# A change to a kernel

A Trainium2 kernel in raw Bass. Each change is traced through the code before it is run; then its result is given, and at the end why.

## The inputs

From the reference program:

~~~python
D_MODEL = 1024
BATCH = 1
SEQ = 512
DEPTH = 1
CHUNK = 64
HEAD_DIM = 64
N_HEADS_FOX = 8
N_HEADS_CHUNK = 8
WIDTH_FOX = N_HEADS_FOX * HEAD_DIM
WIDTH_CHUNK = N_HEADS_CHUNK * HEAD_DIM
LEFT_CHUNKS = 8
BAND_CHUNKS = LEFT_CHUNKS + 1
REL_CLIP = 128
Q_BLOCK = 128
D_FF = 2816
CONV_WIDTH = 3
LN_EPS = 1e-5
N_MOD = 6
PROJ_SIZES = (WIDTH_FOX, WIDTH_FOX, WIDTH_FOX, N_HEADS_FOX,
              WIDTH_CHUNK, WIDTH_CHUNK, WIDTH_CHUNK, D_MODEL, D_MODEL)
PROJ_COLS = sum(PROJ_SIZES)
DEPTH_2 = 2
N_MIXERS = 2
N_META = 16
N_HEADS = 16
QK_NOPE_DIM = 64
QK_ROPE_DIM = 32
QK_HEAD_DIM = QK_NOPE_DIM + QK_ROPE_DIM
V_HEAD_DIM = 64
Q_LORA_RANK = 384
KV_LORA_RANK = 256
ROPE_THETA = 10000.0
POOL_WINDOWS = (2, 4, 8, 16)
N_POOL_GROUPS = len(POOL_WINDOWS)
POOL_GROUP_DIM = D_MODEL // N_POOL_GROUPS
NORM_EPS = 1e-6
N_MLA_LAYERS = len(range(0, DEPTH_2, N_MIXERS))
N_POOL_LAYERS = DEPTH_2 - N_MLA_LAYERS
_drawn_inputs = setup_inputs
def setup_inputs(seed=0):
    out = dict(first_inputs(seed))
    for name, value in second_inputs(seed + 1).items():
        if name != "x":
            out[name + "_2"] = value
    return out
def setup_inputs(seed=0):
    import zlib
    import numpy as np
    out = dict(_drawn_inputs(seed))
    spreads = {}
    factors = {'rel_bias': 2.98, 'conv_b': 5.038, 'b_ada': 2.886, 'ffn_conv_b_2': 5.217}
    for name, (base, spread) in spreads.items():
        noise = np.random.default_rng([zlib.crc32(name.encode()), seed]).standard_normal(out[name].shape)
        drawn = base * np.exp(spread * noise) if base else spread * noise
        out[name] = __import__('jax').numpy.asarray(drawn.astype(out[name].dtype))
    for name, factor in factors.items():
        out[name] = (out[name] * factor).astype(out[name].dtype)
    return out
~~~

## The kernel

This version passes the check below. Parts that the changes do not touch are left out, as marked.

~~~python
from contextlib import ExitStack
import concourse.bass as bass
from concourse import mybir
P = 128
D = 1024
KD = D // P
S1 = 512
META = 16
S2 = S1 + META
H1 = 8
H2 = 16
FF = 2816
KF = FF // P
# ... lines 14 to 19 left out
BLK = 1024
# ... lines 21 to 43 left out
BATCH = {
# ... lines 45 to 52 left out
NB = {name: b for name, b, _ in STAGES}
CLASSIC = 3
FAST = 11 - CLASSIC
WIN0 = BLK0["up_a"] + NB["up_a"] * CLASSIC
QUAD = 256
# ... lines 58 to 65 left out
TAIL0 = {name: sum(n for _, n in list(TAILS.values())[:j]) for name, j in TAIL_N.items()}
def tiles_in(name, k, before=None):
    return sum(1 for n, _, p in BATCH[name][:before] for j in range(n) if (p + j) % 4 == k)
for _name, _b, _t in STAGES:
    FULL0[_name], FREE0[_name] = _f, list(_u)
    _f += sum(n - 1 for n, _, _ in BATCH[_name]) * (1 if _name in NORMS1 else TAILS.get(_name, (TOLD.get(_name, _t),))[0])
# ... lines 72 to 85 left out
PAIRS1 = 8
NQ1 = S1 // QB
STEPS1 = PAIRS1 * NQ1
FOX1 = PAIRS1 // 2
# ... lines 90 to 98 left out
for _name, _w in [("c", 8), ("b_ada", 48), ("ln1_g", 8), ("ln1_b", 8), ("ln2_g", 8), ("ln2_b", 8),
# ... lines 100 to 102 left out
                  ("cnt", 64), ("conv", 3 * 4 * 2 * KF)]:
# ... lines 104 to 112 left out
def program(nc, xT, meta, stream, ada, vecs, consts, rel, rope, yT):
    with ExitStack() as ctx:
        def sb(name, cols, dt=F32):
            return ctx.enter_context(nc.sbuf_tensor(name, [P, cols], dt))
        def region(*tensors):
            with ExitStack() as over:
                return [over.enter_context(nc.sbuf_tensor(n, [P, c], dt)) for n, c, dt in tensors]
        def sem(name):
            return ctx.enter_context(nc.semaphore(name))
        X = sb("X", KD * S2)
        w_raw = sb("w_raw", RING * BLK)
        w_hi = sb("w_hi", RING * BLK, F32R)
        w_lo = sb("w_lo", RING * BLK, F32R)
# ... lines 126 to 138 left out
        (lnw_r,) = region(("lnw_r", 2 * 8 * KD + WIDE1, F32R))
# ... lines 140 to 142 left out
        (m_out,) = region(("m_out", KD * S2, F32))
        V2, kr = region(("V2", 5 * V_TILE, F32), ("kr", S2, F32))
        (_, sqx) = region(("over_H_hi", KD * S2, F32), ("sqx", KD * S2, F32))
        (ada1_w,) = region(("ada1_w", KD * D, F32))
        H_hi = sb("H_hi", KD * S2, F32R)
        H_lo = sb("H_lo", KD * S2, F32R)
        (_, QK, XC, ada_w, ada_acc) = region(
            ("shift", SHIFT, F32), ("QK", 16 * S1, F32), ("XC", KD * S2, F32), ("ada_w", KD * D, F32),
            ("ada_acc", D, F32))
        (_, _, V_all, rel_raw, rel_hi, rel_lo, q_hi, q_lo, k_hi, k_lo, PT1, ON1, _, sel_bf, F_bf, F_tmp) = region(
            ("shift_", SHIFT, F32), ("over_QK", 16 * S1, F32), ("V_all", NQ1 * H1 * 2 * V_HEAD + 63, F32), ("rel_raw", 2 * 256, F32), ("rel_hi", 2 * 2 * 256, F32R), ("rel_lo", 2 * 2 * 256, F32R),
            ("q_hi", S1, F32R), ("q_lo", S1, F32R), ("k_hi", 2 * S1, F32R), ("k_lo", 2 * S1, F32R),
            ("PT1", 2 * 2 * S1, F32), ("ON1", 8 * P, F32), ("free_", 897, F32), ("sel_bf", 8 * P, BF16), ("F_bf", S1, BF16),
            ("F_tmp", S1, BF16))
        (O_split, mg_hi, mg_lo, gate, acc) = region(
            ("O_split", SHIFT + 16 * S1, F32R), ("mg_hi", KD * S1, F32R), ("mg_lo", KD * S1, F32R),
            ("gate", 4 * S1, F32), ("acc", 4 * S1, F32))
        mid_hi, mid_lo = region(("mid_hi", KF * S2, F32R), ("mid_lo", KF * S2, F32R))
# ... lines 161 to 168 stand in the diff
        (Q2, K2, c_hi, c_lo, cos_t, sin_t) = region(
            ("Q2", H2 * S2, F32), ("K2", KD * S2, F32), ("c_hi", 5 * S2 + C_PAD, F32R),
            ("c_lo", 5 * S2 + C_PAD, F32R), ("cos_t", S2, F32), ("sin_t", S2, F32))
        (_, _, PT2, O2, _, q2_hi, q2_lo, k2_hi, k2_lo) = region(
            ("over_Q2", H2 * S2, F32), ("over_K2", KD * S2, F32), ("PT2", 2 * 4 * S2, F32), ("O2", S2, F32),
            ("over_c", 2560 - S2, F32), ("q2_hi", 2 * S2, F32R), ("q2_lo", 2 * S2, F32R),
            ("k2_hi", 2 * S2, F32R), ("k2_lo", 2 * S2, F32R))
        (_, P2) = region(("below_P2", (H2 + 2 * KD + 1) * S2, F32), ("P2", 3 * S2, F32))
        (OQ_lo, OK_hi) = region(("OQ_lo", H2 * S2 - SHIFT, F32R), ("OK_hi", SHIFT + KD * S2, F32R))
        (_, up_w_hi, up_w_lo) = region(("over_wo", (H2 + KD) * S2, F32), ("up_w_hi", RING * BLK, F32R),
                                       ("up_w_lo", RING * BLK, F32R))
        (_, up1_w_hi, up1_w_lo) = region(("shift1", SHIFT, F32), ("up1_w_hi", RING * BLK, F32R),
                                         ("up1_w_lo", RING * BLK, F32R))
        (_, dq_w_hi, _, dq_w_lo) = region(
            ("over_Q2_head", 5 * S2, F32), ("dq_w_hi", RING * BLK, F32R),
            ("over_K2_tail", (H2 + KD - 5) * S2 - RING * BLK, F32), ("dq_w_lo", RING * BLK, F32R))
        own_room = {"up_a": (up1_w_hi, up1_w_lo), "up_b": (up_w_hi, up_w_lo), "dqkv": (dq_w_hi, dq_w_lo)}
        z_all, band_w = region(("z_all", 5 * D, F32), ("band_w", 4 * P, F32))
        (_, bands) = region(("over_mid", 2 * KF * S2, F32), ("bands", 3 * BAND, F32))
        (_, pool_w) = region(("over_mid_hi", KF * S2, F32), ("pool_w", 2 * BLK, F32))
        PS = ctx.enter_context(nc.psum_tensor("PS", [P, 4, 2 * 512], F32))
        w_in = [sem(f"w_in{i}") for i in range(RING)]
        w_hi_ok, w_lo_ok = sem("w_hi_ok"), sem("w_lo_ok")
# ... lines 192 to 223 left out
        rel_in, rel_ok, rh_ok, rl_ok = sem("rel_in"), sem("rel_ok"), sem("rh_ok"), sem("rl_ok")
# ... lines 225 to 244 left out
        ln2_ok, r02_ok, rs2_ok = halves("ln2_ok"), halves("r02_ok"), halves("rs2_ok")
        wm_ok, xh_ok, sqx_ok = halves("wm_ok"), halves("xh_ok"), halves("sqx_ok")
        th_ok, hi_ok, hh_ok = halves("th_ok"), halves("hi_ok"), halves("hh_ok")
        band_ok, zt_ok, zh_ok, zl_ok = (sem(x) for x in ("band_ok", "zt_ok", "zh_ok", "zl_ok"))
        y1_a, tl1_ok, dg1_ok, row1_ok, rc1_ok, c1_ok = (
            sem(x) for x in ("y1_a", "tl1_ok", "dg1_ok", "row1_ok", "rc1_ok", "c1_ok"))
        sq1_ok, z1_ok, xp1_ok, t1_ok, hi1_ok, hh1_ok = (
            sem(x) for x in ("sq1_ok", "z1_ok", "xp1_ok", "t1_ok", "hi1_ok", "hh1_ok"))
        stat1_ok = halves("stat1_ok")
        s1_in, s1_sum, s3_sum = sem("s1_in"), sem("s1_sum"), sem("s3_sum")
        s2_ok = sem("s2_ok")
        fast_c, C_0 = pv1_done, STEPS1
        fast_hi, fast_lo, W_0 = kh_ok, kl_ok, PAIRS1
        fast_m, MID_0 = ot1_full, PAIRS1
        e_ok, c_ok, E_0 = pt1_act, pt1_dve, STEPS1
        df_ok, dh_ok, dl_ok, D_0 = on1_ok, qh_ok, ql_ok, STEPS1
        def fast_slot(q):
            return (WIN0 + q) % RING
        def fast_part(t, q):
            o = fast_slot(q) * BLK
            return t[:, o:o + BLK]
        def raw_part(x):
            o = (WIN0 + x) % RING * BLK
            return w_raw[:, o:o + BLK]
# ... lines 269 to 276 stand in the diff
            elif p == 3:
                eng.wait_ge(s1_sum, 16 * (f + 1))
            elif p == 4:
                eng.wait_ge(s3_sum, 16 * (f + 1))
            else:
                eng.wait_ge(s2_ok, 2 * f + (1 if p == 2 else 2))
        def wait_hi(eng, f, p):
            if p < 3:
                eng.wait_ge(fast_hi, W_0 + 3 * f + p + 1)
            else:
                eng.wait_ge(w_hi_ok, WIN0 + 4 * f + (p - 3) + 1)
        def wait_lo(eng, f, p):
            if p in (2, 3, 5):
                eng.wait_ge(fast_lo, W_0 + 3 * f + {2: 1, 3: 2, 5: 3}[p])
            else:
                eng.wait_ge(w_lo_ok, WIN0 + 4 * f + {0: 1, 1: 2, 4: 3, 6: 4}[p] + RING)
        def wait_product(eng, f, p, c):
            if c == 0:
                eng.wait_ge(fast_c, C_0 + 7 * f + p + 1)
            elif p < 3:
                eng.wait_ge(fast_m, MID_0 + 3 * f + p + 1)
            else:
                eng.wait_ge(w_used, WIN0 + 4 * f + (p - 3) + 1 + RING)
        def wait_slot(eng, q):
            if q < RING:
                eng.wait_ge(w_used, WIN0 - RING + q + 1 + RING)
            else:
                wait_product(eng, (q - RING) // 7, (q - RING) % 7, 1)
        def acc_of(f, c, part):
            o = QUAD * part
            return PS[:, 2 * (f % 2) + c, o:o + QUAD]
        def fast_u(f, m):
            return PS[:, 2 * (f % 2) + m % 2, 512 * (m // 2):512 * (m // 2) + 512]
        def e_buf(kind, c):
            if kind == 5:
                return e5[:, c * QUAD:(c + 1) * QUAD]
            o = QUAD * (2 * c + kind - 1)
            return w_e[:, o:o + QUAD]
        def quadrants(n, i, j):
            return stream[n:n + 4, :, j * 512 + i * QUAD:j * 512 + (i + 1) * QUAD].rearrange("a p c -> p a c")
        def quad_out(t):
            return t.rearrange("p (a c) -> p a c", a=4)
        def wait_own_room_read(eng):
            eng.wait_ge(w_used, BLK0["up_a"] + NB["up_a"] + RING)
# ... lines 321 to 426 left out
        def wait_tile(eng, name, bi, i, g=0):
            n, end, _ = BATCH[name][bi]
# ... lines 429 to 521 left out
        def k_raw1(p):
            o = (p // FOX1) * 8 + 4 + p % FOX1
# ... lines 524 to 553 left out
        def o_split1(p, lo):
            o = SHIFT + ((p // FOX1) * 8 + 4 * lo + p % FOX1) * S1
# ... lines 556 to 558 left out
        def _(sp):
            for k in range(KD):
                sp.dma_start(X[:, k * S2 + META:(k + 1) * S2], xT[k]).then_inc(x_in[k], 16)
            def load_w(n, slot, at=None):
                if at is None:
                    at = n if n > BLK0["forget"] else (n + 1) % (BLK0["forget"] + 1)
                sp.wait_ge(w_lo_ok, n + 1)
                sp.dma_start(w_raw[:, slot * BLK:(slot + 1) * BLK],
                             stream[ds(at, 1)].rearrange("a p c -> p (a c)")).then_inc(w_in[slot], 16)
            def load_ada(n, slot):
                if isinstance(n, int) and n < KD:
                    pass
                elif isinstance(n, int) and n < 2 * KD:
                    sp.wait_ge(x_in[slot], 16)
                    sp.dma_start(ada1_w[:, slot * D:(slot + 1) * D],
                                 ada[ds(n, 1)].rearrange("a p c -> p (a c)")).then_inc(x_in[slot], 16)
                    return
                elif isinstance(n, int) and n < 3 * KD:
                    c, k = divmod(n - 2 * KD, KD)
                    if k in ADA_PE:
                        sp.wait_ge(ada_pe, c * len(ADA_PE) + ADA_PE.index(k) + 1)
                    else:
                        sp.wait_ge(ada_used, c * ADA_DVE + k + 1)
                else:
                    sp.wait_ge(ada_used, n + (2 * ADA_DVE - 3 * KD + 1))
                sp.dma_start(ada_w[:, slot * D:(slot + 1) * D],
# ... lines 585 to 590 left out
            sp.dma_start(X[:, :].rearrange("p (k t) -> p k t", k=KD)[:, :, 0:META],
# ... lines 592 to 597 left out
            with sp.Fori(0, 2) as g:
# ... lines 599 to 613 left out
                load_w(n, n % 4)
            turns = (WIN0 - n1) // 4
            with sp.Fori(0, turns) as g:
                for j in range(4):
                    load_w(g * 4 + (n1 + j), (n1 + j) % RING, g * 4 + (n1 + j))
            for n in range(n1 + 4 * turns, WIN0):
# ... lines 620 to 634 stand in the diff
            for f in range(FAST):
                load_fast(f)
            n1 = BLK0["down_a"]
            for x in range(2):
                sp.wait_ge(s2_ok, 2 * (FAST - 1) + x + 1)
                load_w(n1 + x, (n1 + x) % RING)
            n1 += 2
            turns = (NBLK - n1) // 4
            with sp.Fori(0, turns) as g:
# ... lines 644 to 647 left out
            for s in range(2):
                a, b = max(META, HALVES[s][0]), HALVES[s][1]
                for k in (0, 1, 5, 2, 3, 6, 4, 7) if s else range(KD):
                    if s and k >= LAST_DVE:
                        sp.wait_ge(pieces_ok, (3, 5, 6)[k - LAST_DVE])
                    else:
                        sp.wait_ge(xh_ok[s], TAIL_N["down_c"] * KD + k + 1)
                    sp.dma_start(yT[k][:, a - META:b - META], X[:, k * S2 + a:k * S2 + b]).then_inc(out_done, 16)
            sp.wait_ge(out_done, 2 * 16 * KD)
        @block.tensor
        def _(pe):
# ... lines 659 to 676 left out
            def batch(name, bi, g, n, blocks, tiles, kks, cols, x, T, h_ready=None, between=None, place=None,
                      between_at=0, begin_tile=None):
                done = 0
                for bi_, b in enumerate(blocks):
                    slot = (BLK0[name] + b) % RING
                    kk = kks[bi_] if isinstance(kks, tuple) else kks
                    pe.wait_ge(w_lo_ok, n + (b + 1 + RING))
                    for m in range(tiles):
# ... lines 685 to 691 left out
                        for k in range(kk):
# ... lines 693 to 696 left out
                            last = mm3(PS[:, (BATCH[name][bi][2] + m) % 4, :], wtile(w_hi, slot, k, m, cols),
                                       wtile(w_lo, slot, k, m, cols), xh, xl, spans(T, name), bi_ == 0 and k == 0,
# ... lines 699 to 727 left out
            def attention1():
                def scores(n):
# ... lines 730 to 733 left out
                    if p >= FOX1:
                        pe.wait_ge(rl_ok, p - FOX1 + 1)
# ... lines 736 to 904 left out
            pe.wait_ge(w_hi_ok, 1)
# ... lines 906 to 919 left out
            with pe.Fori(0, 2) as g:
                for b in range(4):
                    slot = (BLK0["v"] + b) % RING
                    pe.wait_ge(w_lo_ok, g * 4 + (BLK0["v"] + b + 1 + RING))
# ... lines 924 to 944 left out
            with pe.Fori(0, 2) as g:
                n = g * 12 + BLK0["merge"]
                batch("merge", 0, g, n, range(0, 4), 4, 2, 4, hx(S1), S1)
                pe.wait_ge(o1_lo, FOX1)
                batch("merge", 1, g, n, range(4, 6), 4, 2, 4, ox("fox"), S1)
                batch("merge", 2, g, n, range(6, 10), 4, 2, 4, hx(S1), S1)
                pe.wait_ge(o1_lo, PAIRS1)
# ... lines 952 to 959 left out
            def w_ready(n):
                pe.wait_ge(w_lo_ok, n + 1 + RING)
# ... lines 962 to 1260 left out
            def pool_tiles0():
                for k in range(KD):
                    if k % 4 == 0:
                        pe.wait_ge(w_hi_ok, BLK0["pool"] + k // 4 + 1)
# ... lines 1265 to 1352 left out
            def product(f, p):
                q = 7 * f + p
                wait_lo(pe, f, p)
                if f == 0 and p in (2, 3, 4, 6):
                    pe.wait_ge(dl_ok, D_0 + {2: 1, 3: 2, 4: 3, 6: 4}[p])
# ... lines 1358 to 1390 left out
            def begin_down_a(m):
                if m >= 2:
                    pe.wait_ge(free[m - 2], FREE0["down_a"][m - 2] + 1)
# ... lines 1394 to 1403 left out
            for g in range(2):
                for b in range(4):
# ... lines 1406 to 1409 left out
                    pe.wait_ge(w_lo_ok, g * 4 + (BLK0["uq"] + b + 1 + RING))
# ... lines 1411 to 1423 left out
            for b in range(2):
                slot = (BLK0["uk"] + b) % RING
                pe.wait_ge(w_lo_ok, BLK0["uk"] + b + 1 + RING)
# ... lines 1427 to 1435 left out
            for b in range(2):
                slot = (BLK0["uv"] + b) % RING
                pe.wait_ge(w_lo_ok, BLK0["uv"] + b + 1 + RING)
# ... lines 1439 to 1482 left out
        def _(gp):
            gp.sem_inc(w_lo_ok, RING)
            gp.sem_inc(fin_ok, 2)
            def lower(n, slot):
                gp.wait_ge(w_hi_ok, n + 1)
                o = slice(slot * BLK, (slot + 1) * BLK)
                gp.tensor_tensor(w_lo[:, o], w_raw[:, o], w_hi[:, o].bitcast(F32), ALU.subtract)\
                  .then_inc(w_lo_ok, 1)
            def lower_pieces(name, a=0, b=RING):
                for n in range(BLK0[name] + a, BLK0[name] + b):
                    gp.wait_ge(w_hi_ok, n + 1)
# ... lines 1494 to 1496 left out
                    ins.then_inc(w_lo_ok, 1)
            def lower_ahead(name):
                hi, lo = own_room[name]
                for n in range(BLK0[name], BLK0[name] + RING):
                    gp.wait_ge(w_hi_ok, n + 1)
                    o = slice(n % RING * BLK, (n % RING + 1) * BLK)
                    gp.tensor_tensor(lo[:, o], w_raw[:, o], hi[:, o].bitcast(F32), ALU.subtract).then_inc(w_lo_ok, 1)
            def lower1(l):
                for k in POOL_LOWERS:
# ... lines 1506 to 1508 left out
                    gp.tensor_tensor(h1(H_lo, k, 0), h1(work, k % 2, 0), h1(H_hi, k, 0).bitcast(F32), ALU.subtract)\
# ... lines 1510 to 1521 left out
            def lower_heads1():
                def split_q(p, i):
# ... lines 1524 to 1529 left out
                    gp.tensor_tensor(q_lo[:, o], q_raw1(p, i), q_hi[:, o].bitcast(F32), ALU.subtract)\
                      .then_inc(ql_ok, 1)
                def split_k(p):
# ... lines 1533 to 1537 left out
                    gp.tensor_tensor(k_part1(k_lo, p), k_raw1(p), k_part1(k_hi, p).bitcast(F32), ALU.subtract)\
                      .then_inc(kl_ok, 1)
                def split_rel(p):
                    gp.wait_ge(rel_ok, 2 * (p - FOX1) + 2)
                    if p >= FOX1 + 2:
                        gp.wait_ge(s1_full, NQ1 * (p - 1))
                    gp.tensor_copy(rel_part1(rel_hi, p), rel_raw[:, :]).then_inc(rh_ok, 1)
                    gp.wait_ge(rh_ok, p - FOX1 + 1)
                    gp.tensor_tensor(rel_part1(rel_lo, p), rel_raw[:, :], rel_part1(rel_hi, p).bitcast(F32),
                                     ALU.subtract).then_inc(rl_ok, 1)
# ... lines 1548 to 1551 left out
                for p in range(1, PAIRS1):
                    split_k(p)
                    split_q(p, 0)
                    if p >= FOX1:
# ... lines 1556 to 1558 left out
            def lower_doubled(n):
                slot = n % RING
                gp.wait_ge(w_hi_ok, n + 1)
                parts = zip(doubled(w_lo, n, slot), doubled(w_raw, n, slot), doubled(w_hi, n, slot))
                for i, ((lo, _), (_, raw), (hi, _)) in enumerate(parts):
                    ins = gp.tensor_tensor(lo, raw, hi.bitcast(F32), ALU.subtract)
                    if i == 3:
                        ins.then_inc(w_lo_ok, 1)
            def lower_qk2(p, par):
                for j, name in enumerate(("q", "k")):
# ... lines 1569 to 1571 left out
                    gp.tensor_tensor(head_part(name, par, 0), head_raw(name, p, par),
                                     head_part(name, par, 1).bitcast(F32), ALU.subtract).then_inc(stg_lo, 1)
                gp.wait_ge(stg_lo, p * 4 + (2 * par + 2))
            def finish_o2(p, late):
# ... lines 1576 to 1581 left out
                gp.tensor_tensor(O2[:, c], twice2[:, c], half2[:, c], ALU.subtract).then_inc(fin_ok, 1)
            def lower_o2(p):
                gp.wait_ge(o_hi, p + 2)
                gp.tensor_tensor(OQ_lo[:, ds(p * (2 * S2), S2)], O2[:, :],
                                 OK_hi[:, ds(p * S2 + SHIFT, S2)].bitcast(F32), ALU.subtract).then_inc(o_lo, 1)
# ... lines 1587 to 1589 left out
            gp.wait_ge(h_ok, 4)
            lower_blocks(2, BLK0["merge"])
            lower_heads1()
            lower_blocks(BLK0["merge"] + RING, BLK0["up_a"])
            lower_ahead("up_a")
            lower1(0)
            lower_blocks(BLK0["up_a"] + RING, WIN0)
# ... lines 1597 to 1619 stand in the diff
                    fast_lower(f + 1, 0)
                    fast_lower(f + 1, 1)
            lower_blocks(BLK0["down_a"], BLK0["dqkv"])
            lower_ahead("dqkv")
            lower1(1)
            lower_blocks(BLK0["dqkv"] + RING, BLK0["uq"])
# ... lines 1626 to 1628 left out
            gp.wait_ge(w_lo_ok, BLK0["wo"] + RING)
            for par, rows in enumerate(TURNED):
                gp.wait_ge(rope_hi, par + 1)
                gp.tensor_tensor(k2_lo[rows, par * S2:(par + 1) * S2], kr[rows, :],
                                 k2_hi[rows, par * S2:(par + 1) * S2].bitcast(F32), ALU.subtract)\
# ... lines 1634 to 1636 left out
            gp.wait_ge(w_lo_ok, BLK0["wo"] + 2 + RING)
# ... lines 1638 to 1664 left out
            gp.wait_ge(w_lo_ok, BLK0["pool"] + RING)
            gp.wait_ge(w_hi_ok, BLK0["pool"] + 2)
            gp.sem_inc(w_lo_ok, 2)
# ... lines 1668 to 1685 left out
        def _(act_):
# ... lines 1687 to 1689 left out
            def log_and_exp():
                act_.preload_act_table_set("natural_log_exp_and_others")
            def copy(out, in_, scale=1.0):
                return act_.activation(out, in_, ACT.Copy, scale=scale)
            def upper(name, b, g=0):
                n = BLK0[name] + b
                slot = n % RING
                per = NB[name]
                act_.wait_ge(w_in[slot], g * (16 * per // RING) + 16 * (n // RING + 1))
                act_.wait_ge(w_used, g * per + (n + 1))
                if isinstance(g, int) and BLK0["uq"] <= n + g * per < BLK0["uk"]:
                    for i, ((out, _), (_, raw)) in enumerate(zip(doubled(w_hi, n, slot), doubled(w_raw, n, slot))):
                        ins = copy(out, raw)
                        if i == 3:
                            ins.then_inc(w_hi_ok, 1)
                else:
                    o = slice(slot * BLK, (slot + 1) * BLK)
                    copy(w_hi[:, o], w_raw[:, o]).then_inc(w_hi_ok, 1)
            def stage(name, g=0, take=None, done=0):
                b = RING + done
                for bi, (_, end, _) in enumerate(BATCH[name]):
                    while b < end + RING:
                        upper(name, b, g)
# ... lines 1713 to 1745 left out
            def take_first(name):
# ... lines 1747 to 1749 left out
                def take(_):
                    for m in range(4):
                        wait_tile(act_, name, 0, m)
                        tile = full_row(m_out, m, name)
                        copy(tile, PS[:, m, COL2 + FIRST.get(name, 0):COL2 + S2]).then_inc(out_sem(name, 0, m), 1)
# ... lines 1755 to 1759 left out
            def upper_ahead(before, name, i, used=1):
# ... lines 1761 to 1765 left out
                copy(own_room[name][0][:, o], w_raw[:, o]).then_inc(w_hi_ok, 1)
# ... lines 1767 to 1771 left out
            def take_half(name, s, tiles=range(4)):
                if s == 0:
                    act_.wait_ge(sum4_ok, cnt_["four"])
                for i in tiles:
# ... lines 1776 to 1778 left out
                    copy(hf(m_out, i + 4, s, name), psum_half(i, s, name), gain).then_inc(free[i] if s else mo_a, 1)
# ... lines 1780 to 1790 left out
            def round_h(s, base, k):
                act_.wait_ge(th_ok[s], base + k + 1)
                copy(hf(H_hi, k, s), hf(work, k % 2, s)).then_inc(hi_ok[s], 1)
            def grow_pool(b):
# ... lines 1795 to 1801 left out
                ins.then_inc(w_hi_ok, 1)
            def upper_over_pool(b):
# ... lines 1804 to 1808 left out
                copy(w_hi[:, o], w_raw[:, o]).then_inc(w_hi_ok, 1)
# ... lines 1810 to 1814 left out
            def take_z(i):
# ... lines 1816 to 1820 left out
                copy(z_tile(i)[0:tn], PS[0:tn, z_psum(i), :], zroot(i)[0:tn]).then_inc(zh_ok, 1)
# ... lines 1822 to 1825 left out
            def take_out(m):
                copy(hf(m_out, m, 1), pool_ps(m, 1), v1("pool_scale", m)).then_inc(free[m % 4], 1)
            def split(n, T, hi, scale=None, shift=None):
                for k in range(n):
# ... lines 1830 to 1836 left out
                    copy(hi(k), ht(work, k % 2, T)).then_inc(t_hi, 1)
            def round_q1(p, i):
                copy(q_hi[:, i * QB:(i + 1) * QB], q_raw1(p, i)).then_inc(qh_ok, 1)
            def round_k1(p):
                copy(k_part1(k_hi, p), k_raw1(p)).then_inc(kh_ok, 1)
            def load_rel1(p):
                if p > FOX1:
                    act_.wait_ge(rl_ok, p - FOX1)
                h = 2 * (p - FOX1)
                act_.dma_start(rel_raw[:, :].rearrange("p (h c) -> p h c", h=2),
                               rel[h:h + 2].rearrange("h p c -> p h c")).then_inc(rel_in, 16)
            def attention1():
# ... lines 1849 to 1855 left out
                def weights(n):
# ... lines 1857 to 1859 left out
                    copy(pt_part1(n, 0), pt_psum1(n, 0)).then_inc(pt1_act, 1)
                def take_out(p):
                    act_.wait_ge(ot1_full, p + 1)
                    copy(o_split1(p, 0), o_turned1()).then_inc(o1_hi, 1)
                for n in range(STEPS1):
# ... lines 1865 to 1869 left out
                    if i == 0 and FOX1 <= p + 1 < PAIRS1:
# ... lines 1871 to 1874 left out
                take_out(PAIRS1 - 1)
            def stage_head(p, par, j):
                name = ("q", "k")[j]
                copy(head_part(name, par, 1), head_raw(name, p, par)).then_inc(stg_hi, 1)
            def attention2():
# ... lines 1880 to 1895 left out
                def round_o(p):
                    act_.wait_ge(fin_ok, p * 2 + 4)
                    copy(OK_hi[:, ds(p * S2 + SHIFT, S2)], O2[:, :]).then_inc(o_hi, 1)
                def weights(p, t, first):
# ... lines 1900 to 1903 left out
                    copy(pt2(par, 0, 0, QB), PS[:, 2, 512 * (t % 2):512 * (t % 2) + QB]).then_inc(pt0_ok, 1)
                def step(p, t, first, last):
# ... lines 1906 to 1909 left out
                    if first and t == 2:
                        upper("uv", RING + 1)
# ... lines 1912 to 1924 left out
                turn_sums(p, 0, 1)
                turn_sums(p, 1, 0)
                turn_sums(p, 1, 1)
                round_o(p)
            def fast_upper(f, p):
# ... lines 1930 to 1936 stand in the diff
                elif kind == 5:
                    act_.wait_ge(dl_ok, D_0 + 4)
                wait_product(act_, f, {1: 0, 2: 2, 5: 3}[kind], c)
                copy(e_buf(kind, c), acc_of(f, c, 1 if kind == 5 else 2)).then_inc(e_ok, 1)
            def last_tap(g, m, u):
# ... lines 1942 to 1949 left out
                    wait_product(act_, f, 6, m - 2)
                last_tap(CLASSIC + f, m, fast_u(f, m))
            def gate_silu(g, j):
                wait_out(act_, "up_a", 0, 2 * j, g)
                y = ht(work, 2 * j, S1)
# ... lines 1955 to 1963 stand in the diff
                copy(ht(mid1_hi, k, S1), ht(mid_f, k, S1)).then_inc(midh_ok, 1)
            def ffn1():
                def take(g, u, behind_taps=None):
                    for m in range(4):
                        wait_tile(act_, "up_a", 0, m, g)
# ... lines 1969 to 1975 left out
                    for j in range(2):
                        gate_silu(g, j)
                upper("up_a", RING + 1)
                take(0, turn0, lambda: upper("up_a", RING + 2))
                upper("up_a", RING + 3)
                behind_first()
                stage("up_a", 1, lambda bi: take(1, psum1))
                for d, (hi, x) in enumerate(((D6_hi, D6), (D5_hi, D5), (D7_hi, D7), (D4_hi, D4))):
                    act_.wait_ge(df_ok, D_0 + (2 if d == 3 else 1))
                    copy(hi[:, :], x[:, :]).then_inc(dh_ok, 1)
                for p in range(3):
                    fast_upper(0, p)
# ... lines 1988 to 2006 stand in the diff
                    if f + 1 < FAST:
                        fast_upper(f + 1, 0)
# ... lines 2009 to 2035 stand in the diff
                last_uppers("down_a")
            def ffn(up, down, T, layer, mid0, behind_first=None, behind_up=None):
                a = FIRST.get(down, 0)
                def take(g, u, behind_taps=None):
                    act_.wait_ge(midl_ok, g * 2 + (mid0 + 1))
                    for m in range(4):
                        wait_tile(act_, up, 0, m, g)
                        c = layer * 8 * KF + 4 * m
# ... lines 2044 to 2052 left out
                    for j in range(2):
                        act_.wait_ge(mid_ok, g * 2 + (mid0 + j + 1))
                        copy(mid_hi[:, ds((g * 2 + j) * S2 + a, T - a)], ht(work, 2 * j + 1, T)[:, a:])\
                            .then_inc(midh_ok, 1)
                upper(up, RING + 1)
                take(0, turn0 if T == S1 else psum2, lambda: upper(up, RING + 2))
                upper(up, RING + 3)
                if T == S1:
# ... lines 2061 to 2063 left out
                    log_and_exp()
                    behind_up()
                    stage(down, 0)
                else:
                    with act_.Fori(1, 11) as g:
                        stage(up, g, lambda bi: take(g, psum2))
                    log_and_exp()
                    take_first(down)
                last_uppers(down)
            def grow_x():
                for k in range(KD):
                    copy(x1(k), x1(k), ALPHA).then_inc(xa_ok, 1)
# ... lines 2076 to 2090 left out
            def take_row1(l, s, i):
                act_.wait_ge(row1_ok, value1(l, s, i))
                to = {2: h1(RS, 0, s), 3: gate[:, s * HALF1:(s + 1) * HALF1], 4: h1(work, 3, s)}[i]
                copy(to, spread1(i, s)).then_inc(rc1_ok, 1)
# ... lines 2095 to 2101 left out
            def round1(l, s, k):
# ... lines 2103 to 2107 left out
                copy(h1(H_hi, k, s), w).then_inc(hi1_ok, 1)
            def norm1(name):
                l = NORMS1[name]
                for s in range(2):
# ... lines 2112 to 2124 left out
                    for k in range(KD):
# ... lines 2126 to 2128 left out
                        if s and l == 0 and k == KD - 1:
                            upper("up_a", RING)
# ... lines 2131 to 2179 left out
            def take_merge(g, bi):
                for m in range(4):
# ... lines 2182 to 2189 left out
                    if bi == 3:
                        act_.wait_ge(a_ok, g * 4 + (4 + m + 1))
                        copy(mg_hi[:, ds((g * 4 + m) * S1, S1)], acc[:, m * S1:(m + 1) * S1]).then_inc(mh_ok, 1)
# ... lines 2193 to 2203 left out
            def behind_up():
# ... lines 2205 to 2209 left out
                copy(metas(H_hi), RS[:, 256:256 + KD * META].rearrange("p (k t) -> p k t", k=KD)).then_inc(meta_ok, 1)
# ... lines 2211 to 2232 left out
            copy(ht(Q2, 4, S2), psum2(0)).then_inc(out_sem("dqkv", 1, 0), 1)
# ... lines 2234 to 2244 left out
            def take_uqs(g, bi):
                take_uq(g, bi, 0)
                if (g, bi) == (0, 1):
                    for k in range(2):
                        cnt_["t"] += 1
                        act_.wait_ge(t_ok, cnt_["t"])
                        copy(ht(c_hi, 3 + k, S2), ht(K2, 2 + k, S2)).then_inc(t_hi, 1)
# ... lines 2252 to 2256 left out
            def take_uk(bi):
                for m in range(4):
                    wait_tile(act_, "uk", bi, m)
                    copy(ht(K2, 4 * bi + m, S2), psum2(m)).then_inc(out_sem("uk", bi, m), 1)
                if bi == 0:
                    for par, rows in enumerate(TURNED):
                        act_.wait_ge(kr_ok, 2 * par + 2)
                        copy(k2_hi[rows, par * S2:(par + 1) * S2], kr[rows, :]).then_inc(rope_hi, 1)
# ... lines 2265 to 2345 left out
            copy(psum_half(1, 1, "down_c"), hf(RS, 0, 1, "down_c")).then_inc(ln2_ok[1], 1)
        @block.vector
        def _(v):
# ... lines 2349 to 2550 left out
            def attention1():
                def far(p):
                    v.wait_ge(rel_in, 16 * (p - FOX1 + 1))
# ... lines 2554 to 2652 left out
            def take_merge(g):
# ... lines 2654 to 2664 left out
                for m in range(4):
                    v.wait_ge(mh_ok, g * 4 + (m + 1))
                    o = (g * 4 + m) * S1
                    v.tensor_tensor(mg_lo[:, ds(o, S1)], acc[:, m * S1:(m + 1) * S1],
                                    mg_hi[:, ds(o, S1)].bitcast(F32), ALU.subtract).then_inc(ml_ok, 1)
# ... lines 2670 to 2775 left out
            def lower1(l, s, k):
                v.wait_ge(hi1_ok, tile1(l, s, k))
                w, hi, lo = h1(work, k % 2, s), h1(H_hi, k, s).bitcast(F32), h1(H_lo, k, s)
                v.tensor_tensor(lo, w, hi, ALU.subtract).then_inc(hh1_ok, 1)
# ... lines 2780 to 2816 left out
            def ffn(up, T, layer, y0, mid0, a=0):
                def body(g, psum=lambda m: psumT(m, T)):
                    for j in range(2):
                        for tap in range(2):
                            for m in (2 * j, 2 * j + 1):
                                if tap == 0:
                                    v.wait_ge(y_ok, g * 4 + (y0 + m + 1))
                                elif m == 2 * j:
# ... lines 2825 to 2828 left out
                                w = v1("conv", g * 16 + (layer * 8 * KF + 4 * m + 1 - tap))
# ... lines 2830 to 2836 left out
                    for j in range(2):
                        v.wait_ge(midh_ok, g * 2 + (mid0 + j + 1))
                        o = (g * 2 + j) * S2 + a
                        v.tensor_tensor(mid_lo[:, ds(o, T - a)], ht(work, 2 * j + 1, T)[:, a:],
                                        mid_hi[:, ds(o, T - a)].bitcast(F32), ALU.subtract).then_inc(midl_ok, 1)
                loop(11, 4, body)
            def ffn1():
                def taps(g, j, u):
                    for tap in range(2):
                        for m in (2 * j, 2 * j + 1):
                            if tap == 0:
                                v.wait_ge(y_ok, g * 4 + m + 1)
                            elif m == 2 * j:
# ... lines 2850 to 2864 left out
                def operands():
                    wait_own_room_read(v)
                    w = vec[:, VEC["conv"] + 16 * CLASSIC + 8:VEC["conv"] + 16 * 11 + 8]
                    w = w.rearrange("p (g x) -> p g x", x=16)[:, :, 0:8].rearrange("p g (m t) -> p g m t", t=4)[:, :, :, 0:3]
                    chain.done(v.tensor_scalar(w, w, -1.0, None, ALU.mult))
                    for k in range(0, KD, 2):
                        cols = slice(k * S2, (k + 2) * S2)
                        h, l = (t[:, cols].rearrange("p (k t) -> p k t", t=S2)[:, :, META:] for t in (H_hi, H_lo))
                        chain.done(v.tensor_tensor(R[:, k * S1:(k + 2) * S1].rearrange("p (k t) -> p k t", t=S1),
                                                   h.bitcast(F32), l.bitcast(F32), ALU.add))
                    chain.wait()
                    parts = R[:, :].rearrange("p (i j t) -> p i j t", i=4, j=2)
                    b11, b12, b21, b22 = (parts[:, :, j, t * QUAD:(t + 1) * QUAD] for j in range(2) for t in range(2))
                    d6, d5, d7, d4 = (d[:, :].rearrange("p (i t) -> p i t", i=4) for d in (D6, D5, D7, D4))
                    chain.done(v.tensor_tensor(d5, b11, b12, ALU.subtract))
                    chain.done(v.tensor_tensor(d7, b22, b12, ALU.subtract))
                    chain.wait()
                    v.scalar_tensor_tensor(d6, d5, -1.0, b22, ALU.mult, ALU.subtract).then_inc(df_ok, 1)
                    v.wait_ge(df_ok, D_0 + 1)
                    v.scalar_tensor_tensor(d4, d6, -1.0, b21, ALU.mult, ALU.subtract).then_inc(df_ok, 1)
                def lower_operands():
                    for d, (hi, lo, x) in enumerate(((D6_hi, D6_lo, D6), (D5_hi, D5_lo, D5), (D7_hi, D7_lo, D7),
                                                     (D4_hi, D4_lo, D4))):
                        v.wait_ge(dh_ok, D_0 + d + 1)
                        v.tensor_tensor(lo[:, :], x[:, :], hi[:, :].bitcast(F32), ALU.subtract).then_inc(dl_ok, 1)
# ... lines 2890 to 2907 stand in the diff
                        v.wait_ge(e_ok, E_0 + 6 * f + 5 + c)
                        v.tensor_tensor(acc_of(f, c, 3), acc_of(f, c, 2), e_buf(5, c), ALU.add).then_inc(c_ok, 1)
                    else:
                        v.wait_ge(e_ok, E_0 + 6 * f + 3 + c)
                        u = fast_u(f, c)
                        v.tensor_tensor(u, u, w_e[:, 2 * c * QUAD:2 * (c + 1) * QUAD], ALU.add).then_inc(c_ok, 1)
                def lower_mid(k):
                    v.wait_ge(midh_ok, k + 1)
                    v.tensor_tensor(ht(mid1_lo, k, S1), ht(mid_f, k, S1), ht(mid1_hi, k, S1).bitcast(F32), ALU.subtract)\
# ... lines 2917 to 2924 stand in the diff
                for f in range(FAST):
# ... lines 2926 to 2952 stand in the diff
            ffn1()
            v.wait_ge(meta_ok, 2)
            chain.done(v.tensor_reduce(RS[:, 128:144], PS[:, 0, 512:512 + KD * META].rearrange("p (k t) -> p t k", t=META),
                                       AX.X, ALU.add))
            chain.wait()
# ... lines 2958 to 2969 left out
            v.tensor_tensor(metas(H_lo), RS[:, 256:256 + KD * META].rearrange("p (k t) -> p k t", k=KD),
                            metas(H_hi).bitcast(F32), ALU.subtract).then_inc(meta_ok, 1)
            take_first1("down_a", 5)
            norm1("down_a", 5)
# ... lines 2974 to 3006 left out
            def weigh_ps(name, gain, i0, base, k):
# ... lines 3008 to 3012 left out
                elif k > WEIGH_ADD:
                    v.wait_ge(xh_ok[1], j * KD + k)
                elif k == WEIGH_ADD:
# ... lines 3016 to 3041 left out
            def lower_h(s, base, h0, k):
                v.wait_ge(hi_ok[s], h0 + k + 1)
                v.tensor_tensor(hf(H_lo, k, s), hf(work, k % 2, s), hf(H_hi, k, s).bitcast(F32), ALU.subtract)\
# ... lines 3045 to 3071 left out
            def make_bands():
# ... lines 3073 to 3078 left out
                v.wait_ge(midl_ok, 2 * KF + 1)
# ... lines 3080 to 3148 left out
            def lower_kv(k):
                cnt_["hi"] += 1
                v.wait_ge(t_hi, cnt_["hi"])
                v.tensor_tensor(ht(c_lo, 3 + k, S2), ht(K2, 2 + k, S2), ht(c_hi, 3 + k, S2).bitcast(F32),
                                ALU.subtract).then_inc(h_ok, 1)
# ... lines 3154 to 3364 left out
~~~

## The check

Each version is built for the chip and then run in the instruction-level simulator with its race detector on. The run must end, and the outputs must be finite and agree with the reference within bounds. A version can fail by a data race, a semaphore race, a deadlock, NaN or inf, wrong values, a read of memory that it has not written, or a refusal by the build. The simulator fills memory that was never written with NaN and refuses most reads of bytes that still belong to an earlier tile.

## Change 1, to the kernel above

~~~diff
--- before.py
+++ after.py
@@ -161,8 +161,9 @@
         mid_f, _ = region(("mid_f", KF * S2, F32), ("over_mid_f", KF * S2, F32))
         mid1_lo, mid1_hi = region(("mid1_lo", KF * S2, F32R), ("mid1_hi", KF * S2, F32R))
         (_, w_s1, w_s2, w_e, D6_hi, D6_lo, D5_hi, D5_lo, D7_hi, D7_lo, D4_hi, D4_lo) = region(
-            ("below_w_s1", KF * S2, F32), ("w_s1", BLK, F32), ("w_s2", BLK, F32), ("w_e", 4 * QUAD, F32),
+            ("below_w_s1", KF * S2, F32), ("w_s1", 2 * S2, F32), ("w_s2", 2 * S2, F32), ("w_e", 2 * S2, F32),
             *((f"D{d}_{part}", 4 * QUAD, F32R) for d in (6, 5, 7, 4) for part in ("hi", "lo")))
+        (_, w_s1_odd) = region(("below_w_s1_odd", (KF - 4) * S2, F32), ("w_s1_odd", BLK, F32))
         (_, e5) = region(("below_e5", (KF - 1) * S2, F32), ("e5", 2 * QUAD, F32))
         (_, R, D6, D5, D7, D4) = region(
             ("below_R", 6 * S2, F32), ("R", KD * S1, F32), *((f"D{d}", 4 * QUAD, F32) for d in (6, 5, 7, 4)))
@@ -269,8 +270,11 @@
         def wait_raw(eng, f, x):
             n = WIN0 + 4 * f + x
             eng.wait_ge(w_in[n % RING], 16 * (n // RING + 1))
-        def fast_src(p):
-            return (raw_part(0), raw_part(1), w_s2[:, :], w_s1[:, :], raw_part(2), w_s2[:, :], raw_part(3))[p]
+        def s1_part(f):
+            return w_s1_odd[:, :] if f % 2 else w_s1[:, 0:BLK]
+        s2_part = w_s2[:, 0:BLK]
+        def fast_src(f, p):
+            return (raw_part(0), raw_part(1), s2_part, s1_part(f), raw_part(2), s2_part, raw_part(3))[p]
         def wait_src(eng, f, p):
             if p in (0, 1, 6):
                 wait_raw(eng, f, {0: 0, 1: 1, 6: 3}[p])
@@ -620,15 +624,15 @@
                 load_w(n, n % 4)
             def load_fast(f):
                 n = WIN0 + 4 * f
-                for x, (i, j) in ((0, (0, 0)), (None, (1, 0)), (2, (0, 0)), (1, (0, 1)), (3, (1, 1))):
-                    if x is None:
-                        if f:
-                            sp.wait_ge(fast_lo, W_0 + 3 * (f - 1) + 2)
-                        else:
-                            wait_own_room_read(sp)
-                        sp.dma_start(quad_out(w_s1[:, :]), quadrants(n, i, j)).then_inc(s1_in, 16)
-                        continue
-                    sp.wait_ge(w_lo_ok, n + {0: 0, 1: 1, 2: 2, 3: 3}[x] + 1)
+                if f >= 2:
+                    sp.wait_ge(fast_lo, W_0 + 3 * (f - 2) + 2)
+                elif f:
+                    sp.wait_ge(dl_ok, D_0 + 4)
+                else:
+                    wait_own_room_read(sp)
+                sp.dma_start(quad_out(s1_part(f)), quadrants(n, 1, 0)).then_inc(s1_in, 16)
+                for x, (i, j) in ((0, (0, 0)), (2, (0, 0)), (1, (0, 1)), (3, (1, 1))):
+                    sp.wait_ge(w_lo_ok, n + x + 1)
                     if f and x < 2:
                         sp.wait_ge(s2_ok, 2 * (f - 1) + x + 1)
                     sp.dma_start(quad_out(raw_part(x)), quadrants(n, i, j)).then_inc(w_in[(n + x) % RING], 16)
@@ -1597,23 +1601,23 @@
             def add_sums(f, part):
                 if part == 1:
                     gp.wait_ge(s1_in, 16 * (f + 1))
-                    gp.dma_start(quad_out(w_s1[:, :]), quadrants(WIN0 + 4 * f, 1, 1), accum_op=ALU.add).then_inc(s1_sum, 16)
+                    gp.dma_start(quad_out(s1_part(f)), quadrants(WIN0 + 4 * f, 1, 1), accum_op=ALU.add).then_inc(s1_sum, 16)
                 else:
                     wait_raw(gp, f, 2)
                     gp.dma_start(quad_out(raw_part(2)), quadrants(WIN0 + 4 * f, 1, 0), accum_op=ALU.add).then_inc(s3_sum, 16)
             def fast_lower(f, p):
                 wait_hi(gp, f, p)
                 q = 7 * f + p
-                gp.tensor_tensor(fast_part(w_lo, q), fast_src(p), fast_part(w_hi, q).bitcast(F32), ALU.subtract)\
+                gp.tensor_tensor(fast_part(w_lo, q), fast_src(f, p), fast_part(w_hi, q).bitcast(F32), ALU.subtract)\
                   .then_inc(w_lo_ok, 1)
             add_sums(0, 1)
             add_sums(0, 3)
             fast_lower(0, 0)
             fast_lower(0, 1)
             for f in range(FAST):
-                fast_lower(f, 4)
                 if f + 1 < FAST:
                     add_sums(f + 1, 1)
+                fast_lower(f, 4)
                 fast_lower(f, 6)
                 if f + 1 < FAST:
                     add_sums(f + 1, 3)
@@ -1930,7 +1934,7 @@
                 q = 7 * f + p
                 wait_src(act_, f, p)
                 wait_slot(act_, q)
-                copy(fast_part(w_hi, q), fast_src(p)).then_inc(fast_hi if p < 3 else w_hi_ok, 1)
+                copy(fast_part(w_hi, q), fast_src(f, p)).then_inc(fast_hi if p < 3 else w_hi_ok, 1)
             def keep(f, kind, c):
                 if f:
                     act_.wait_ge(c_ok, E_0 + 4 * (f - 1) + (1 if kind == 5 else 3) + c)
@@ -1955,9 +1959,11 @@
                 act_.activation(y, y, ACT.Silu).then_inc(s_ok, 1)
             def round_mid(k):
                 act_.wait_ge(mid_ok, k + 1)
-                if k < 3:
+                if k < 2:
+                    act_.wait_ge(fast_lo, W_0 + 3 * (FAST - 2) + 2)
+                elif k < 4:
                     act_.wait_ge(fast_lo, W_0 + 3 * FAST)
-                elif k < 5:
+                elif k < 6:
                     act_.wait_ge(c_ok, E_0 + 4 * FAST)
                 else:
                     act_.wait_ge(w_used, BLK0["down_a"] + RING)
@@ -1988,19 +1994,23 @@
                 take(2, psum1)
                 for f in range(FAST):
                     g = CLASSIC + f
-                    fast_upper(f, 3)
                     if f:
                         fast_tap(f - 1, 2)
                         fast_tap(f - 1, 3)
-                        gate_silu(g - 1, 0)
+                    fast_upper(f, 3)
                     keep(f, 1, 0)
                     keep(f, 1, 1)
                     fast_upper(f, 4)
                     if f:
-                        gate_silu(g - 1, 1)
+                        gate_silu(g - 1, 0)
                     fast_upper(f, 5)
                     keep(f, 2, 0)
                     keep(f, 2, 1)
+                    if f:
+                        gate_silu(g - 1, 1)
+                    if f == FAST - 1:
+                        round_mid(0)
+                        round_mid(1)
                     fast_upper(f, 6)
                     keep(f, 5, 0)
                     keep(f, 5, 1)
@@ -2009,27 +2019,29 @@
                         fast_upper(f + 1, 1)
                     else:
                         upper("down_a", 0)
-                        for k in range(3):
-                            round_mid(k)
                         upper("down_a", 1)
+                        round_mid(2)
+                        round_mid(3)
                     fast_tap(f, 0)
                     fast_tap(f, 1)
                     if f + 1 < FAST:
                         fast_upper(f + 1, 2)
                     else:
                         upper("down_a", 2)
+                round_mid(4)
+                round_mid(5)
                 fast_tap(FAST - 1, 2)
                 fast_tap(FAST - 1, 3)
+                upper("down_a", 3)
                 gate_silu(10, 0)
-                upper("down_a", 3)
+                for k in range(6, 9):
+                    round_mid(k)
                 gate_silu(10, 1)
-                log_and_exp()
-                for k in range(3, 9):
-                    round_mid(k)
                 for b in range(4, 11):
                     upper("down_a", b)
                     for k in range(2 * b + 1, min(2 * b + 3, KF)):
                         round_mid(k)
+                log_and_exp()
                 behind_up()
                 for b in range(11, NB["down_a"] + RING):
                     upper("down_a", b)
@@ -2890,18 +2902,18 @@
                 def fast_lower(f, p):
                     wait_hi(v, f, p)
                     q = 7 * f + p
-                    v.tensor_tensor(fast_part(w_lo, q), fast_src(p), fast_part(w_hi, q).bitcast(F32), ALU.subtract)\
+                    v.tensor_tensor(fast_part(w_lo, q), fast_src(f, p), fast_part(w_hi, q).bitcast(F32), ALU.subtract)\
                         .then_inc(fast_lo, 1)
                 def sum2(f):
                     v.wait_ge(s1_sum, 16 * (f + 1))
                     wait_raw(v, f, 0)
                     if f:
                         v.wait_ge(fast_lo, W_0 + 3 * f)
-                    v.tensor_tensor(w_s2[:, :], w_s1[:, :], raw_part(0), ALU.add).then_inc(s2_ok, 1)
+                    v.tensor_tensor(s2_part, s1_part(f), raw_part(0), ALU.add).then_inc(s2_ok, 1)
                 def sum4(f):
                     wait_raw(v, f, 1)
                     v.wait_ge(fast_lo, W_0 + 3 * f + 1)
-                    v.tensor_tensor(w_s2[:, :], w_s2[:, :], raw_part(1), ALU.add).then_inc(s2_ok, 1)
+                    v.tensor_tensor(s2_part, s2_part, raw_part(1), ALU.add).then_inc(s2_ok, 1)
                 def join(f, p, c):
                     wait_product(v, f, p, c)
                     if p == 4:
@@ -2917,8 +2929,8 @@
                         .then_inc(midl_ok, 1)
                 body(0, turn0)
                 add_means()
+                operands()
                 body(1, psum1)
-                operands()
                 lower_operands()
                 sum2(0)
                 body(2, psum1)
@@ -2926,27 +2938,31 @@
                     g, u = CLASSIC + f, (lambda m: fast_u(f, m))
                     fast_lower(f, 2)
                     fast_lower(f, 3)
+                    sum4(f)
                     if f:
                         taps(g - 1, 1, lambda m: fast_u(f - 1, m))
-                    sum4(f)
+                    fast_lower(f, 5)
                     if f:
                         gated(g - 1, 0)
                         gated(g - 1, 1)
-                    fast_lower(f, 5)
-                    join(f, 4, 0)
-                    join(f, 4, 1)
                     if f + 1 < FAST:
                         sum2(f + 1)
                     else:
-                        for k in range(3):
-                            lower_mid(k)
+                        lower_mid(0)
+                        lower_mid(1)
+                    join(f, 4, 0)
+                    join(f, 4, 1)
                     join(f, 5, 0)
                     join(f, 5, 1)
                     taps(g, 0, u)
+                lower_mid(2)
+                lower_mid(3)
                 taps(10, 1, lambda m: fast_u(FAST - 1, m))
+                lower_mid(4)
+                lower_mid(5)
                 gated(10, 0)
                 gated(10, 1)
-                for k in range(3, KF):
+                for k in range(6, KF):
                     lower_mid(k)
             take_first1("out", 2)
             norm1("out", 2)
~~~

### Trace

1. Hunks in order.
 - Regions: `w_s1`, `w_s2`, `w_e` become `2 * S2` columns each. New `w_s1_odd` starts at `(KF - 4) * S2`.
 - `s1_part(f)` alternates between the two buffers; `fast_src` takes `f`.
 - SP `load_fast`: the `w_s1` load moves first, and its wait changes to `fast_lo` of f-2, to `dl_ok` for f=1, or to own-room for f=0. It increments `s1_in`.
 - GpSimd: `add_sums(f + 1, 1)` moves ahead of `fast_lower(f, 4)`. It waits `s1_in` and increments `s1_sum`.
 - ACT: the `round_mid` waits are re-cut at 2/4/6. Taps, `gate_silu`, `round_mid` and `log_and_exp` are reordered.
 - Vector: `operands()`, `sum4`, `fast_lower(f,5)`, `sum2`, the joins and `lower_mid` are reordered.

2. Layout of the upper half (over `mid1_hi`), counted from its start.
 - `w_s1` is 0..1056 (tiles 0,1), `w_s2` 1056..2112 (tiles 2,3), `w_e` 2112..3168 (tiles 4,5).
 - The eight D parts run 3168..11360, inside 11616.
 - The new `round_mid` thresholds 2/4/6 match these tiles.

3. Layout of the lower half (`mid_f`/`mid1_lo`).
 - `w_s1_odd` is 18*528 = 9504..10528.
 - `R` starts at 3168, `D6` at 7264, `D5` at 8288, `D7` at 9312, `D4` at 10336..11360. `e5` is 11088..11600.
 - So `w_s1_odd` overlaps `D7` and `D4`. Can the f=1 load overwrite them while they are still read? The SP line `sp.wait_ge(dl_ok, D_0 + 4)` follows all four lowerings, and each of those waits for `dh_ok`, so both readers are finished.

4. `w_s1_odd` also covers `mid_f` tiles 18 and 19, which belong to `gated(9, ·)`, called at f=7.
 - The last readers are ACT's `fast_upper(7,3)` and Vector's `fast_lower(7,3)`.
 - Vector issues `fast_lower(7,3)`, which waits for that ACT copy, before `gated(9,0)`. Between them Vector's `fast_lower(7,5)` waits for ACT's `fast_upper(7,5)`, which waits for `sum4(7)`, issued after `fast_lower(7,3)`. The write therefore follows the reads.

5. `round_mid(0)` and `round_mid(1)` at f=7 wait `fast_lo` for W_0+3*6+2, which is `fast_lower(6,3)`, the last reader of even `w_s1`. `round_mid(2)` waits W_0+24, which is `fast_lower(7,5)`, the last reader of `w_s2`. Tiles 4 and 5 wait for all the joins. These are covered.

6. Deadlock, ACT against Vector, at a middle f.
 - ACT's `fast_tap(f-1,2)` needs product (f-1,6), whose low part GpSimd has already produced.
 - `fast_upper(f,3)` needs the same product through `wait_slot`, so the swap adds no dependence.
 - `gate_silu(g-1,1)` comes after `keep(f,2)`, which needs product 2. Product 2 needs `fast_lower(f,2)`, the first Vector item of the trip.
 - Vector's `sum2(f+1)` needs `s1_sum` for f+1, which now leaves GpSimd early. No cycle is seen in the printed waits.

7. Deadlock, SP against GpSimd.
 - `add_sums(f+1,1)` waits for `s1_in`.
 - SP reaches that load after `load_fast(f)`, whose last wait is for GpSimd's `fast_lower(f-1,6)`, issued in the previous trip.
 - For f=1, the chain behind `dl_ok` holds no wait on `s1_in` or `s1_sum`. No cycle.

8. Is `s1_in` still one DMA at a time? For F≥2, SP issues s1(F) after x=3 of F-1. That waits for `fast_lower(F-2,6)`, which GpSimd issues after its `s1_in` wait for F-1. Those are ordered.
 - For F=1 the x waits of `load_fast(0)` are `w_lo_ok` WIN0+1..WIN0+4, which classic blocks satisfy (counter offset RING).
 - The remaining wait is `dl_ok` D_0+4, from `lower_operands()`, which Vector runs before `sum2(0)`. Nothing in that chain waits on `s1_in` or `s1_sum`.
 - The removed wait, `fast_lo` W_0+2, came after `sum2(0)` and so after `s1_sum` 16.
 - So the s1(0) and s1(1) DMAs can both be in flight on `s1_in`, and GpSimd's `wait_ge(s1_in, 16)` can be met by a mix of their increments.

9. `s1_sum` has the same question. In the old order `add_sums(f+1,1)` followed `fast_lower(f,4)`. That waits for ACT's `fast_upper(f,4)`, which follows `fast_upper(f,3)` with its wait on `s1_sum` 16*(f+1). So accumulate f had landed before accumulate f+1 was issued.
 - New order at f=0: GpSimd runs `add_sums(0,1)`, `add_sums(0,3)`, `fast_lower(0,0)`, `fast_lower(0,1)`, `add_sums(1,1)`.
 - `fast_lower(0,1)` waits `fast_hi` W_0+2, set by ACT's `fast_upper(0,1)`, which waits only for raw part 1 and a slot. `s1_sum` is not in that chain.
 - The `s1_in` 32 wait leads back to SP and `dl_ok`, which does not contain it either.
 - Middle trip, f=3: the preceding GpSimd item is `fast_lower(3,1)`, and SP's chain holds `fast_lower(2,3)` and `sum4(2)`. None of these waits for `s1_sum` 64.
 - So accumulates f and f+1 share `s1_sum` with nothing ordering the second after the first's completion or after the waits for it.

10. Does being on one queue close this? The Trainium skill's DMA page says completion is not FIFO per issuing engine. It adds that two in-flight DMAs on one semaphore can satisfy a wait before the first has landed. The kernel itself waits `x_in[slot]` for 16 before the ada1 load that reuses that semaphore on the same SP queue. The separate buffers protect the bytes of the second transfer, not the count read by `sum2(f)` and `fast_upper(f,3)`.

11. Remaining places. `s3_sum` keeps its order: `add_sums(f+1,3)` still follows `fast_lower(f,4)`, which waits for it through ACT. `w_in` loads still wait for the lowering of the prior block. The bodies of `taps`, `gated`, `last_tap` and parts of `product` are left out.

12. Weighing. The layout and data ordering of the new buffer close, and no deadlock shows. What is lost is the ordering of shared DMA semaphores: `s1_in` between f=0 and f=1, met first, and `s1_sum` at every f. These orderings are absent on every schedule, so a detector that works from ordering should report a semaphore race on `s1_in` or `s1_sum`. A pass would require the detector to count DMAs of one queue as ordered.

Verdict before the run: it fails with a semaphore race (chance of passing: 14 in 100).

### Result

The version failed with a semaphore race.

~~~text
SemaphoreRace: SP (I-344) increments semaphore 251:s1_in from 16 to 32 and is not ordered after Pool (I-11998)'s wait for it >= 16, which can be met by SP (I-334) (incremented it to 16) and also by this update: on hardware the wait may pass after either.
~~~

## Trying a fix

Step 8 found this: SP (I-334) and SP (I-344) are `load_fast(0)` and `load_fast(1)`, raising `s1_in` to 16 and 32 under Pool's wait for 16. Step 9 names the same slip on `s1_sum`. Each issuer must wait for the earlier transfers' full count.

~~~diff
--- before.py
+++ after.py
@@ -631,4 +631,6 @@
                 else:
                     wait_own_room_read(sp)
+                if f:
+                    sp.wait_ge(s1_in, 16 * f)
                 sp.dma_start(quad_out(s1_part(f)), quadrants(n, 1, 0)).then_inc(s1_in, 16)
                 for x, (i, j) in ((0, (0, 0)), (2, (0, 0)), (1, (0, 1)), (3, (1, 1))):
@@ -1602,4 +1604,6 @@
                 if part == 1:
                     gp.wait_ge(s1_in, 16 * (f + 1))
+                    if f:
+                        gp.wait_ge(s1_sum, 16 * f)
                     gp.dma_start(quad_out(s1_part(f)), quadrants(WIN0 + 4 * f, 1, 1), accum_op=ALU.add).then_inc(s1_sum, 16)
                 else:
~~~

Each increment of `s1_in` and `s1_sum` now follows the increments that every earlier wait counted, which makes those waits safe. Both new waits are for transfers issued earlier by the same engine: the load has no later dependency, and the accumulate had its `s1_in` wait before issue, so no cycle arises. The remaining risk is a second fault in the reordered taps, `round_mid` or left-out waits that the first report hid. Chance of passing: 80 in 100.

The patched version passed the check.

The run confirms that the patched version, not run on a chip, passes. It cures both slips and keeps the buffers and the moved calls; it gives up the overlap of the first two `w_s1` loads and of successive accumulates. Step 8 shows `s1_in` already ordered from the third load on, so that wait was needed only at f=1. "Each issuer must wait" is too strong: order after the earlier wait would do. The `s1_sum` wait was not tested alone.

## Why change 1 failed

For a wait for at least a count, an uncounted increment is safe when it is ordered after the wait, or after the increments that the wait counted. The ground is the DMA page's rule that step 10 cites.

Before change 1 the first form held: `fast_lo` W_0+2 put the second load behind `sum2(0)`, and so behind Pool's wait. The `s2_ok` 1 wait of the raw part 0 load, which then came before it on SP, did the same, and the move took that away too.

A chip could be harmed: Pool could accumulate onto a half-landed `w_s1`. It is likely rare, since four other loads are issued between s1(0) and s1(1).

The trace in hindsight. The forecast was right, and by the true cause. Step 8 decided it: `dl_ok` D_0+4 replaces `fast_lo` W_0+2, and the chain behind it holds no wait on `s1_in` or `s1_sum`.

The sums recount: 18 × 528 = 9504, D parts 3168 to 11360, W_0+24, `s1_sum` 64.

Steps 6, 7 and 8 lean on `RING`, whose value is left out. Step 11 admits unseen bodies.

The second fault, `s1_sum` in step 9, was not reported by either run. In the patched version `gp.wait_ge(s1_sum, 16 * f)` puts each accumulate after the earlier ones have landed.

To carry over. When a DMA is moved earlier, for instance because its destination is now double-buffered, check its completion semaphore too: if two DMAs share it and a wait counts the first but not the second, the second must still be ordered after each such wait, or after the first's own completion.
